# A change to a kernel

A Trainium2 kernel in Tile. Each change is traced through the code before it is run; then its result is given, and at the end why.

## The inputs

From the reference program:

~~~python
D_MODEL = 1024
BATCH = 1
SEQ = 256
DEPTH = 2
GRID_W = 64
CTX_LEN = 256
HEAD_DIM = 64
A_Q_HEADS = 8
A_KV_HEADS = 2
C_Q_HEADS = 8
C_KV_HEADS = 2
WINDOW = 128
BLOCK = 128
CONV_CH = D_MODEL // 2
CONV_K = 3
D_FF = 2816
N_BRANCH = 3
N_MOD = 9
ROPE_THETA = 10000.0
EPS = 1e-6
NEG_INF = -1e30
SCALE = HEAD_DIM ** -0.5
A_Q = A_Q_HEADS * HEAD_DIM
A_KV = A_KV_HEADS * HEAD_DIM
C_Q = C_Q_HEADS * HEAD_DIM
C_KV = C_KV_HEADS * HEAD_DIM
KV_SIZES = (A_KV, A_KV, C_KV, C_KV)
IN_SIZES = KV_SIZES + (A_Q, C_Q, CONV_CH, CONV_CH, CONV_CH)
KV_COLS = sum(KV_SIZES)
IN_COLS = sum(IN_SIZES)
kernel_name = 'hybrid_dit_parallel_mixers'
_drawn_inputs = setup_inputs
def setup_inputs(seed: int = 0) -> dict:
    key = jax.random.key(seed)
    ks = jax.random.split(key, 20)
    def nrm(k, shape, scale):
        return jax.random.normal(k, shape, jnp.float32) * scale
    return {
        'x': nrm(ks[0], (BATCH, SEQ, D_MODEL), 1.0),
        'c': nrm(ks[1], (BATCH, D_MODEL), 1.0),
        'ctx': nrm(ks[2], (BATCH, CTX_LEN, D_MODEL), 1.0),
        'c_ctx': nrm(ks[3], (D_MODEL,), 1.0),
        'w_ada': nrm(ks[4], (DEPTH, D_MODEL, N_MOD * D_MODEL), 0.5 * D_MODEL ** -0.5),
        'b_ada': nrm(ks[5], (DEPTH, N_MOD * D_MODEL), 0.02),
        'norm_g': 1.0 + nrm(ks[6], (DEPTH, 3, D_MODEL), 0.05),
        'ffn_w_gate': nrm(ks[7], (DEPTH, 2, D_MODEL, D_FF), D_MODEL ** -0.5),
        'ffn_w_up': nrm(ks[8], (DEPTH, 2, D_MODEL, D_FF), D_MODEL ** -0.5),
        'ffn_w_down': nrm(ks[9], (DEPTH, 2, D_FF, D_MODEL), D_FF ** -0.5),
        'w_in': nrm(ks[10], (DEPTH, D_MODEL, IN_COLS), D_MODEL ** -0.5),
        'qk_g': 1.0 + nrm(ks[11], (DEPTH, 4, HEAD_DIM), 0.05),
        'sink_a': nrm(ks[12], (DEPTH, A_Q_HEADS), 0.5),
        'conv_w': nrm(ks[13], (DEPTH, CONV_K, CONV_CH), CONV_K ** -0.5),
        'w_pa': nrm(ks[14], (DEPTH, A_Q, D_MODEL), A_Q ** -0.5),
        'w_pb': nrm(ks[15], (DEPTH, CONV_CH, D_MODEL), CONV_CH ** -0.5),
        'w_pc': nrm(ks[16], (DEPTH, C_Q, D_MODEL), C_Q ** -0.5),
        'w_gate': nrm(ks[17], (DEPTH, D_MODEL, N_BRANCH * D_MODEL), D_MODEL ** -0.5),
        'b_gate': nrm(ks[18], (DEPTH, N_BRANCH * D_MODEL), 0.02),
        'w_o': nrm(ks[19], (DEPTH, D_MODEL, D_MODEL), D_MODEL ** -0.5),
    }
def setup_inputs(seed=0):
    import zlib
    import numpy as np
    out = dict(_drawn_inputs(seed))
    spreads = {}
    factors = {'ctx': 2.978, 'qk_g': 8.0, 'sink_a': 8.0, 'b_gate': 8.0}
    for name, (base, spread) in spreads.items():
        noise = np.random.default_rng([zlib.crc32(name.encode()), seed]).standard_normal(out[name].shape)
        drawn = base * np.exp(spread * noise) if base else spread * noise
        out[name] = __import__('jax').numpy.asarray(drawn.astype(out[name].dtype))
    for name, factor in factors.items():
        out[name] = (out[name] * factor).astype(out[name].dtype)
    return out
~~~

## The kernel

This version passes the check below. Parts that the changes do not touch are left out, as marked.

~~~python
from contextlib import ExitStack
import concourse.bass as bass
from concourse import mybir
from concourse._compat import with_exitstack
F32 = mybir.dt.float32
F32R = mybir.dt.float32r
BF16 = mybir.dt.bfloat16
I32 = mybir.dt.int32
AF = mybir.ActivationFunctionType
ALU = mybir.AluOpType
AX = mybir.AxisListType
P = 128
D = 1024
KD = D // P
S = 256
T = 2 * S
DEPTH = 2
DFF = 2816
KF = DFF // P
NMOD = 9
NH = 8
HD = 64
CONV = 512
EPS = 1e-6
SCALE = HD ** -0.5
WB = 256
TAIL = 2
HEAD = 2
LAG_SQ, LAG_RSTD, LAG_MOD, LAG_QS, LAG_SM = 1.3, 2.0, 1.3, 6.5, 6.0
IDN, COS, SIN, MSK, BLK, CONST_COLS = 0, 128, 384, 640, 896, 898
class Queue:
    def __init__(self):
        self.now, self.count, self.steps = 0.0, 0, []
    def put(self, lag, tag, step):
        self.count += 1
        self.steps.append((self.now + lag, self.count, tag, step))
    def passed(self, span):
        self.now += span
        while self.steps and min(self.steps)[0] <= self.now:
            self.take(min(self.steps))
    def finish(self, *tags):
        while any(s[2] in tags for s in self.steps):
            self.take(min(s for s in self.steps if s[2] in tags))
    def take(self, step):
        self.steps.remove(step)
        step[3]()
@with_exitstack
def trunk(ctx, tc, x, c, ctxt, c_ctx, w_ada, b_ada, norm_g, ffn_w_gate, ffn_w_up, ffn_w_down,
          w_in, qk_g, sink_a, conv_w, w_pa, w_pb, w_pc, w_gate, b_gate, w_o, consts, out):
    nc = tc.nc
    const = ctx.enter_context(tc.tile_pool(name="const", bufs=1))
    act = ctx.enter_context(tc.tile_pool(name="act", bufs=1))
    rawp = ctx.enter_context(tc.tile_pool(name="rawp", bufs=3))
    wsp = ctx.enter_context(tc.tile_pool(name="wsp", bufs=3))
    small = ctx.enter_context(tc.tile_pool(name="small", bufs=2))
    acc_p = ctx.enter_context(tc.tile_pool(name="acc", bufs=4, space=bass.MemoryType.PSUM))
    aux_p = ctx.enter_context(tc.tile_pool(name="aux", bufs=4, space=bass.MemoryType.PSUM))
    def acc():
        return acc_p.tile([P, T], F32, tag="acc", name="acc")
    def aux():
        return aux_p.tile([P, T], F32, tag="aux", name="aux")
    def rows(ap):
        return ap.rearrange("(k p) -> k p", p=P)
    def load_rows(t, r0, ap, engine):
        k = ap.shape[0]
        engine.dma_start(out=t[r0:r0 + k, :], in_=ap)
        return r0 + k
    cst = const.tile([P, CONST_COLS], F32, name="cst")
    nc.sync.dma_start(out=cst[:, IDN:IDN + P], in_=consts[:, IDN:IDN + P])
    xp = ctx.enter_context(ExitStack())
    xin_p = xp.enter_context(tc.tile_pool(name="xin", bufs=2))
    xin = []
    for src in (x[0], ctxt[0]):
        t = xin_p.tile([P, 2, D], F32, tag="xin", name="xin")
# ... lines 75 to 77 left out
    ident = cst[:, IDN:IDN + P]
# ... lines 79 to 81 left out
    rb = xin_p.tile([P, P], F32, name="rb", bufs=1)
# ... lines 83 to 88 left out
    def vector_rows(i, engine):
        ri = xin_p.tile([P, P], F32, tag="rows", name="ri", bufs=2)
        r = load_rows(ri, 0, rows(b_ada[i]), engine)
        r = load_rows(ri, r, norm_g[i].rearrange("a (k p) -> (a k) p", p=P), engine)
        return ri, load_rows(ri, r, rows(b_gate[i]), engine)
    vl_rows = [vector_rows(0, nc.scalar)]
    ones = const.tile([P, P], F32, name="ones")
    nc.vector.memset(ones, 1.0)
    expo = const.tile([P, 4], F32, name="expo")
    nc.vector.memset(expo, -0.5)
    def transposed_rows(t, n, name):
        ps = aux()
        nc.tensor.transpose(ps[:, :n], t[:n, :], ident[:n, :n])
        v = const.tile([P, n], F32, name=name)
        nc.vector.tensor_copy(v, ps[:, :n])
        return v
    c32 = const.tile([P, KD, 32], F32, name="c32")
# ... lines 106 to 113 left out
    ident_b = const.tile([P, P], BF16, name="ident_b")
    mask_b = const.tile([P, 2, P], BF16, name="mask_b")
    sel = const.tile([P, 32], F32, name="sel")
    pick = const.tile([P, 2, 32], F32, name="pick")
    sink_t = const.tile([P, DEPTH, NH], F32, name="sink_t")
    nsink_t = const.tile([P, DEPTH, NH], F32, name="nsink_t")
    def load_rest():
        nc.sync.dma_start(out=cst[:, P:], in_=consts[:, P:])
        nc.sync.dma_start(
            out=sink_t.rearrange("p l h -> p (l h)"),
            in_=sink_a.rearrange("l h -> (l h)").unsqueeze(0).to_broadcast([P, DEPTH * NH]),
        )
        vl_rows.append(vector_rows(1, nc.sync))
    def make_rest():
        vl.append(transposed_rows(*vl_rows[1], "vl1"))
        nc.vector.tensor_copy(ident_b, ident)
        nc.vector.tensor_copy(mask_b, cst[:, MSK:MSK + 2 * P].rearrange("p (a b) -> p a b", a=2))
        nc.vector.memset(sel, 0.0)
        nc.vector.tensor_copy(sel[:, 0:2], blk2)
        nc.vector.memset(pick, 0.0)
        for v in range(2):
            nc.vector.memset(pick[:, v, v:v + 1], 1.0)
        nc.vector.tensor_scalar(out=nsink_t, in0=sink_t, scalar1=-1.0, scalar2=None, op0=ALU.mult)
    def b_ada_v(i, k0, n):
        return vl[i][:, k0:k0 + n]
    def norm_v(i, a):
        return vl[i][:, 72 + KD * a:72 + KD * (a + 1)]
    def b_gate_v(i, k):
        return vl[i][:, 96 + k:97 + k]
    def load(src, k0, kc, c0, ncols=WB):
        raw = rawp.tile([P, KD, WB], F32, tag="raw", name="raw")
        nc.sync.dma_start(
            out=raw[:, :kc, :ncols],
            in_=src[k0 * P:(k0 + kc) * P, c0:c0 + ncols].rearrange("(k p) f -> p k f", p=P),
        )
        return raw
    def split_w(raw, kc, cols):
        wh = wsp.tile([P, KD, P], F32R, tag="wh", name="wh")
        wl = wsp.tile([P, KD, P], F32R, tag="wl", name="wl")
        nc.scalar.activation(out=wh[:, :kc], in_=raw[:, :kc, cols], func=AF.Copy)
        nc.vector.tensor_tensor(
            out=wl[:, :kc], in0=raw[:, :kc, cols], in1=wh[:, :kc].bitcast(F32), op=ALU.subtract
        )
        return wh, wl
    def split_x(xh, xl, src):
        nc.scalar.activation(out=xh, in_=src, func=AF.Copy)
        nc.vector.tensor_tensor(out=xl, in0=src, in1=xh.bitcast(F32), op=ALU.subtract)
    queue = Queue()
    def mm_chunk(ps, w, x, k0, kc, kt, ts):
        wh, wl = w
        for k in range(kc):
            xh, xl = (t[:, ts] for t in x(k0 + k))
            first, last = k0 + k == 0, k0 + k == kt - 1
            nc.tensor.matmul(ps, wh[:, k, :], xh, start=first, stop=False)
            nc.tensor.matmul(ps, wh[:, k, :], xl, start=False, stop=False)
            nc.tensor.matmul(ps, wl[:, k, :], xh, start=False, stop=last)
            queue.passed(3 * (ts.stop - ts.start) / 2400)
    mods = {}
    ada_ps = {}
    def ada_start(i):
        mods[i] = const.tile([P, NMOD * KD, 2], F32, name=f"mods{i}")
    def ada_load(pool, i, a, kp):
        raw = pool.tile([P, KD, WB], F32, tag="adar", name="adar", bufs=6)
        c0 = a * D + kp * WB
        nc.sync.dma_start(out=raw, in_=w_ada[i][:, c0:c0 + WB].rearrange("(k p) f -> p k f", p=P))
        return raw
    def ada_part(raw, i, a, kp):
        ps = aux()
        for k in range(KD):
            r4 = raw[:, k].rearrange("p (m j r) -> p j m r", j=4, r=32)
            for j in range(4):
                nc.tensor.matmul(
                    ps[32 * j:32 * j + 32, :WB // 4], c32[:, k, :], r4[:, j], start=(k == 0), stop=(k == KD - 1)
                )
        ada_done(i, a, ps, 2 * kp, 2)
    def ada_done(i, a, ps, k0=0, n=KD):
        tt = small.tile([P, S], F32, tag="t1k", name="ada_t", bufs=2)
        nc.vector.transpose(out=tt[:, :32 * n], in_=ps[:, :32 * n])
        m = mods[i][:, KD * a + k0:KD * a + k0 + n, :]
        nc.vector.tensor_tensor(
            out=m, in0=tt[:, :32 * n].rearrange("p (m r) -> p m r", r=32)[:, :, 0:2],
            in1=b_ada_v(i, KD * a + k0, n).unsqueeze(2).to_broadcast([P, n, 2]), op=ALU.add,
        )
        if a % 3 == 1:
            nc.vector.scalar_tensor_tensor(
                out=m, in0=m, scalar=1.0,
                in1=norm_v(i, a // 3)[:, k0:k0 + n].unsqueeze(2).to_broadcast([P, n, 2]),
                op0=ALU.add, op1=ALU.mult,
            )
        elif a in (2, 8):
            nc.vector.tensor_scalar(out=m, in0=m, scalar1=0.5, scalar2=None, op0=ALU.mult)
    class Side:
        def __init__(self):
            self.todo, self.loaded, self.acc, self.full = [], [], None, None
        def load(self, pool):
            if self.todo:
                i, a, k = self.todo.pop(0)
                raw = pool.tile([P, D], F32, tag="adar", name="adar", bufs=2)
                nc.sync.dma_start(out=raw, in_=w_ada[i][k * P:(k + 1) * P, a * D:(a + 1) * D])
                self.loaded.append((i, a, k, raw))
        def add(self, pool):
            if not self.loaded:
                return
            i, a, k, raw = self.loaded.pop(0)
            if k == 0:
                self.acc = pool.tile([P, 2, D], F32, tag="adac", name="adac", bufs=1)
            for v in range(2):
                if k == 0:
                    nc.vector.tensor_scalar(
                        out=self.acc[:, v], in0=raw, scalar1=c32[:, k, v:v + 1], scalar2=None, op0=ALU.mult
                    )
                else:
                    nc.vector.scalar_tensor_tensor(
                        out=self.acc[:, v], in0=raw, scalar=c32[:, k, v:v + 1], in1=self.acc[:, v],
                        op0=ALU.mult, op1=ALU.add,
                    )
            if k == KD - 1:
                self.full = (i, a, self.acc)
        def rows(self):
            if self.full is None:
                return
            i, a, acc_t = self.full
            self.full = None
            ps = aux()
            for v in range(2):
                r4 = acc_t[:, v].rearrange("p (m j r) -> p j m r", j=4, r=32)
                for j in range(4):
                    nc.tensor.matmul(
                        ps[32 * j:32 * j + 32, :S], pick[:, v], r4[:, j], start=(v == 0), stop=(v == 1)
                    )
            ada_done(i, a, ps)
        def step(self, pool, n):
            for _ in range(n):
                self.rows()
                self.add(pool)
                self.load(pool)
        def flush(self, pool):
            while self.loaded or self.full:
                self.rows()
                self.add(pool)
    ada_side = Side()
    def mod_v(i, a, k, v):
        return mods[i][:, KD * a + k, v:v + 1]
    xT = act.tile([P, KD, T], F32, name="xT")
    ssq = act.tile([P, T], F32, name="ssq")
    def square(k, ts, fold):
        if k == 0:
            nc.scalar.activation(out=ssq[:, ts], in_=xT[:, k, ts], func=AF.Square)
            return None
        sq = small.tile([P, T], F32, tag="t2k", name="sq", bufs=4)[:, :ts.stop - ts.start]
        nc.scalar.activation(out=sq, in_=xT[:, k, ts], func=AF.Square)
        if fold is None:
            return sq
        fold.tensor_tensor(out=ssq[:, ts], in0=ssq[:, ts], in1=sq, op=ALU.add)
    def rsqrt(v, n):
        y = small.tile([P, 32], F32, tag="rs_y", name="rs_y")[:, :n]
        t = small.tile([P, 32], F32, tag="rs_t", name="rs_t")[:, :n]
        nc.vector.tensor_scalar(
            out=y.bitcast(I32), in0=v.bitcast(I32), scalar1=1, scalar2=None, op0=ALU.logical_shift_right
        )
        nc.vector.tensor_scalar(
            out=y.bitcast(I32), in0=y.bitcast(I32), scalar1=-1.0, scalar2=float(0x5F3759DF),
            op0=ALU.mult, op1=ALU.add,
        )
        for _ in range(3):
            nc.vector.scalar_tensor_tensor(out=t, in0=y, scalar=-0.5, in1=y, op0=ALU.mult, op1=ALU.mult)
            nc.vector.tensor_tensor(out=t, in0=t, in1=v, op=ALU.mult)
            nc.vector.scalar_tensor_tensor(out=y, in0=t, scalar=1.5, in1=y, op0=ALU.add, op1=ALU.mult)
        return y
    def new_h():
        return [act.tile([P, KD, T], F32R, tag=t, name=t) for t in ("hh", "hl")]
    def parts_of(h):
        return lambda k: (h[0][:, k], h[1][:, k])
    def rstd(sums):
        var = small.tile([P, 2], F32, tag="var", name="var")
        nc.vector.tensor_scalar(
            out=var, in0=sums, scalar1=1.0 / D, scalar2=EPS, op0=ALU.mult, op1=ALU.add
        )
        nc.gpsimd.tensor_tensor(out=var, in0=var, in1=expo[:, 0:2], op=ALU.pow)
        rr = small.tile([P, 2, P], F32, tag="t1k", name="rr", bufs=2)
        for t in range(2):
            nc.scalar.activation(out=rr[:, t, :], in_=ident, func=AF.Copy, scale=var[:, t:t + 1])
        return rr
    def spread_rows(rr):
        bc = aux()
        for t in range(2):
            nc.tensor.matmul(bc[:, t * P:(t + 1) * P], ones, rr[:, t, :], start=True, stop=True)
        return bc
    def norm(v, loose, i, a, h):
        st = aux()
        parts = [ssq[:, v * S:(v + 1) * S]] + loose
        for t in range(2):
            for e, sq in enumerate(parts):
                nc.tensor.matmul(
                    st[:, t:t + 1], sq[:, t * P:(t + 1) * P], ones[:, 0:1], start=(e == 0), stop=(e == len(parts) - 1)
                )
        rr = rstd(st[:, 0:2])
        ts = slice(v * S, (v + 1) * S)
        def spread():
            bc = spread_rows(rr)
            for e in range(KD // 2):
                queue.put(e * LAG_MOD, v, lambda k=2 * e: modulate(k, bc))
        def modulate(k, bc):
            u = small.tile([P, 2, S], F32, tag="t2k", name="u", bufs=4)
            nc.vector.tensor_tensor(
                out=u, in0=xT[:, k:k + 2, ts], in1=bc[:, :S].unsqueeze(1).to_broadcast([P, 2, S]), op=ALU.mult
            )
            scale, shift = ([mod_v(i, 3 * a + r, k + e, v) for e in range(2)] for r in (1, 0))
            nc.scalar.activation(out=u[:, 0], in_=u[:, 0], func=AF.Identity, scale=scale[0], bias=shift[0])
            nc.gpsimd.tensor_scalar(
                out=u[:, 1], in0=u[:, 1], scalar1=scale[1], scalar2=shift[1], op0=ALU.mult, op1=ALU.add
            )
            split_x(h[0][:, k:k + 2, ts], h[1][:, k:k + 2, ts], u)
        queue.put(LAG_RSTD, v, spread)
    def project(streams, tail, nm, chunk, i, a):
        plan = [(mb, streams) for mb in range(nm)]
        if len(streams) == 2 and tail is not None:
            plan = plan[:-TAIL] + [(mb, (v,)) for v in streams for mb in range(nm - TAIL, nm)]
        loose = {v: [] for v in streams}
        h = None
        for mb, st in plan:
            ts = slice(st[0] * S, (st[-1] + 1) * S)
            pm = chunk(mb, ts)
            for e in range(2):
                k = 2 * mb + e
                for v in st:
                    vs = slice(v * S, (v + 1) * S)
                    nc.vector.scalar_tensor_tensor(
                        out=xT[:, k, vs], in0=pm[e][:, vs], scalar=mod_v(i, a, k, v), in1=xT[:, k, vs],
                        op0=ALU.mult, op1=ALU.add,
                    )
                if tail is not None:
                    sq = square(k, ts, None if k == KD - 1 else nc.gpsimd)
                    if sq is not None:
                        loose[st[0]].append(sq)
            if tail is not None and mb == nm - 1:
                h = h or new_h()
                for v in st:
                    queue.put(LAG_SQ, v, lambda v=v: norm(v, loose[v], *tail, h))
        return h
    def ffn(i, f, h, streams, side, tail, first=None):
        x = parts_of(h)
        with tc.tile_pool(name="ffn", bufs=1) as fp:
            for f0, fn in ((0, 12), (12, 10)):
                g = [fp.tile([P, 12, T], F32R, tag=t, name=t) for t in ("gh", "gl")]
                for fb in range(0, fn, 2):
                    c0 = (f0 + fb) * P
                    given = f0 + fb == 0 and first is not None
                    if not given:
                        raws = [load(w[i, f], 0, KD, c0) for w in (ffn_w_gate, ffn_w_up)]
                    ws = []
                    parts = [(cc, streams) for cc in range(2)]
                    if f0 + fb == 0 and not given:
                        ws = [split_w(raw, KD, slice(0, P)) for raw in raws]
                        if len(streams) == 2:
                            parts = [(cc, (v,)) for v in streams for cc in range(HEAD)] + parts[HEAD:]
                    for cc, st in parts:
                        queue.finish(*st)
                        side(fp)
                        ts = slice(st[0] * S, (st[-1] + 1) * S)
                        fc = fb + cc
                        ps = first[cc] if given else [acc(), acc()]
                        for p, raw in () if given else zip(ps, raws):
                            w = ws.pop(0) if ws else split_w(raw, KD, slice(cc * P, (cc + 1) * P))
                            mm_chunk(p[:, ts], w, x, 0, KD, KD, ts)
                        sg = small.tile([P, T], F32, tag="t2k", name="sg", bufs=4)
                        nc.scalar.activation(out=sg[:, ts], in_=ps[0][:, ts], func=AF.Silu)
                        nc.vector.tensor_tensor(out=sg[:, ts], in0=ps[1][:, ts], in1=sg[:, ts], op=ALU.mult)
                        split_x(g[0][:, fc, ts], g[1][:, fc, ts], sg[:, ts])
                raws_d = {}
                def down(mb, ts, f0=f0, fn=fn, g=g, raws=raws_d):
                    if mb not in raws:
                        raws[mb] = fp.tile([P, 12, WB], F32, tag="rawd", name="rawd", bufs=2)
                        nc.sync.dma_start(
                            out=raws[mb][:, :fn],
                            in_=ffn_w_down[i, f][f0 * P:(f0 + fn) * P, mb * WB:(mb + 1) * WB].rearrange(
                                "(k p) f -> p k f", p=P),
                        )
                    pm = [acc(), acc()]
                    for k0 in (0, fn // 2):
                        side(fp)
                        for e in range(2):
                            w = split_w(raws[mb][:, k0:k0 + fn // 2], fn // 2, slice(e * P, (e + 1) * P))
                            mm_chunk(pm[e][:, ts], w, parts_of(g), k0, fn // 2, fn, ts)
                    return pm
                h = project(streams, tail if f0 else None, KD // 2, down, i, 6 * f + 2)
            ada_side.flush(fp)
        return h
    def mixer(i, h, streams, tail):
        both = len(streams) == 2
        n = S * len(streams)
        nt = n // P
        tl = slice(0, n)
        lat = slice(0, S)
        x = parts_of(h)
        with tc.tile_pool(name="mix", bufs=1) as mp, tc.tile_pool(name="mixt", bufs=2) as tp:
            kk = [mp.tile([P, 2, T], F32R, name=f"kk{b}") for b in range(2)]
            q2 = [mp.tile([P, 2, 4, P], F32R, name=f"q2{e}") for e in range(2)]
            for t in q2:
                nc.gpsimd.memset(t.bitcast(F32), 0.0)
            split_count = []
            vt = [mp.tile([P, 4, P], F32, name=f"vt{b}") for b in range(2)]
            rq = [mp.tile([P, 4, 4, 2], F32, name=f"rq{b}") for b in range(2)]
            def slot(dt=F32):
                return tp.tile([P, 4, T], dt, tag="slot", name="slot", bufs=7)
            def tmp():
                return tp.tile([P, T], F32, tag="tmp", name="tmp", bufs=3)
            def rope(dst, z):
                sh = tmp()
                nc.vector.stream_shuffle(
                    out=sh[:, lat], in_=z[:, lat], mask=list(range(16, 32)) + list(range(16))
                )
                nc.vector.tensor_tensor(out=sh[:, lat], in0=sh[:, lat], in1=sin_t, op=ALU.mult)
                nc.vector.tensor_tensor(out=z[:, lat], in0=z[:, lat], in1=cos_t, op=ALU.mult)
                nc.vector.tensor_tensor(out=dst, in0=z[:, lat], in1=sh[:, lat], op=ALU.add)
            zk, sqk = (slot().rearrange("p a (b s) -> p a b s", b=2) for _ in range(2))
            kT = slot()
            def keys(b, v, w):
                ts = slice(v * S, (v + 1) * S)
                pk = acc()
                mm_chunk(pk[:, ts], w, x, 0, KD, KD, ts)
                nc.scalar.activation(
                    out=zk[:, v, b], in_=pk[:, ts], func=AF.Copy, scale=qkg_v[:, i, 2 * b + 1:2 * b + 2]
                )
                nc.scalar.activation(out=sqk[:, v, b], in_=pk[:, ts], func=AF.Square)
                queue.put(LAG_SQ, "k", lambda: keys_rstd(b, v))
            def keys_rstd(b, v):
                st = aux()
                for t in range(2):
                    nc.tensor.matmul(
                        st[:, 2 * t:2 * t + 2], sqk[:, v, b, t * P:(t + 1) * P], blk2, start=True, stop=True
                    )
                var = small.tile([P, 4], F32, tag="vark", name="vark", bufs=4)
                nc.vector.tensor_scalar(
                    out=var, in0=st[:, 0:4], scalar1=1.0 / HD, scalar2=EPS, op0=ALU.mult, op1=ALU.add
                )
                nc.gpsimd.tensor_tensor(out=var, in0=var, in1=expo, op=ALU.pow)
                rr = sqk[:, v, b].rearrange("p (t j d) -> p t j d", t=2, j=2)
                nc.vector.tensor_copy(
                    rr, var.rearrange("p (t j) -> p t j", t=2).unsqueeze(3).to_broadcast([P, 2, 2, HD])
                )
                queue.put(LAG_RSTD, "k", lambda: keys_normed(b, v))
            def keys_normed(b, v):
                bc = aux()
                for t in range(2):
                    nc.tensor.matmul(
                        bc[:, t * P:(t + 1) * P], sqk[:, v, b, t * P:(t + 1) * P], ident, start=True, stop=True
                    )
                z = zk[:, v, b]
                if v == 0:
                    nc.vector.tensor_tensor(out=z, in0=z, in1=bc[:, lat], op=ALU.mult)
                    rope(kT[:, b, lat], z)
                else:
                    nc.vector.tensor_tensor(out=kT[:, b, S:T], in0=z, in1=bc[:, lat], op=ALU.mult)
                keys_left.remove((b, v))
                if not keys_left:
                    keys_split()
            def keys_split():
                k2 = slot(F32R)
                for b in range(2):
                    for j in range(2):
                        pr, po = (slice(HD * e, HD * (e + 1)) for e in (j, 1 - j))
                        split_x(kk[b][pr, j, :], k2[pr, b, :], kT[pr, b, :])
                        nc.gpsimd.dma_start(out=kk[b][po, j, :], in_=k2[pr, b, :])
            def values(b):
                pv = acc()
                mm_chunk(pv, split_w(raws[b], KD, slice(P, 2 * P)), x, 0, KD, KD, slice(0, T))
                zv = tmp()
                nc.scalar.activation(out=zv, in_=pv, func=AF.Copy)
                queue.put(LAG_SQ, "a", lambda: values_turned(b, zv))
            def values_turned(b, zv):
                tv = aux()
                for t in range(4):
                    nc.tensor.transpose(tv[:, t * P:(t + 1) * P], zv[:, t * P:(t + 1) * P], ident)
                nc.vector.tensor_copy(vt[b].rearrange("p t d -> p (t d)"), tv)
            raws = [load(w_in[i], 0, KD, b * WB) for b in range(2)]
            ws = [split_w(raws[b], KD, slice(0, P)) for b in range(2)]
            keys_left = [(b, v) for v in range(2) for b in range(2)]
            queue.finish(0)
            for b in range(2):
                keys(b, 0, ws[b])
            ws = [split_w(raws[b], KD, slice(0, P)) for b in range(2)]
            queue.finish(1)
            for b in range(2):
                keys(b, 1, ws[b])
            for b in range(2):
                values(b)
            qT, sqs, raw_q = {}, {}, {}
            def queries(b, cc):
# ... lines 503 to 505 left out
                if e == 0:
                    raw = rawp.tile([P, KD, WB], F32, tag="raw", name="raw")
                    for hf in range(2):
                        q0 = 512 + 512 * b + 256 * hf + 128 * pb
                        nc.sync.dma_start(
                            out=raw[:, :, hf * P:(hf + 1) * P],
                            in_=w_in[i][:, q0:q0 + P].rearrange("(k p) f -> p k f", p=P),
                        )
                    raw_q[b] = raw.rearrange("p k (h e d) -> p k h e d", h=2, e=2)
                wh = wsp.tile([P, KD, P], F32R, tag="wh", name="wh")
                wl = wsp.tile([P, KD, P], F32R, tag="wl", name="wl")
                w4 = [w.rearrange("p k (h d) -> p k h d", h=2) for w in (wh, wl)]
                nc.scalar.activation(out=w4[0], in_=raw_q[b][:, :, :, e, :], func=AF.Copy)
                nc.vector.tensor_tensor(
                    out=w4[1], in0=raw_q[b][:, :, :, e, :], in1=w4[0].bitcast(F32), op=ALU.subtract
                )
                pq = acc()
                mm_chunk(pq[:, tl], (wh, wl), x, 0, KD, KD, tl)
                g = qkg_v[:, i, 2 * b:2 * b + 1]
                zq = tmp()
                nc.scalar.activation(out=zq[:, lat], in_=pq[:, lat], func=AF.Copy, scale=g)
                if both:
                    nc.scalar.activation(out=qT[b][:, cc, S:T], in_=pq[:, S:T], func=AF.Copy, scale=g)
                nc.scalar.activation(out=sqs[b][:, cc, tl], in_=pq[:, tl], func=AF.Square)
                rope(qT[b][:, cc, lat], zq)
                if cc == 3:
                    queue.put(LAG_SQ, "a", lambda: queries_sums(b))
            def queries_sums(b):
                pst = aux()
                for cc in range(4):
                    nc.tensor.matmul(
                        pst[32 * cc:32 * cc + 32, tl], sel, sqs[b][:, cc, tl], start=True, stop=True
                    )
                sts = tmp()
                nc.scalar.activation(out=sts[:, tl], in_=pst[:, tl], func=AF.Copy)
                queue.put(LAG_SQ, "a", lambda: queries_rstd(b, sts))
            def queries_rstd(b, sts):
# ... lines 543 to 545 left out
                varq = small.tile([P, 32], F32, tag="varq", name="varq", bufs=1)
# ... lines 547 to 560 left out
            def queries_split(b, t):
                cols = slice(t * P, (t + 1) * P)
                qs = tp.tile([P, 2, 4, P], F32R, tag="qs", name="qs", bufs=2)
                ql = q2[len(split_count) % 2]
                split_count.append(t)
                for j in range(2):
                    pr, po = (slice(HD * e, HD * (e + 1)) for e in (j, 1 - j))
                    split_x(qs[pr, j], ql[pr, j], qT[b][pr, :, cols])
                    nc.gpsimd.dma_start(out=qs[po, j], in_=qs[pr, j])
                return qs, ql
            def keys_of(t):
                return (0, T) if t < 2 else (S, S)
            def softmax(b, t, j, qs):
# ... lines 574 to 576 left out
                sm = small.tile([P, 4], F32, tag="sm", name="sm")
                nm = small.tile([P, 4], F32, tag="nm", name="nm")
# ... lines 579 to 610 left out
                if b == 0:
                    es = small.tile([P, 4], F32, tag="es", name="es")
# ... lines 613 to 622 left out
            def turned(t, pe):
                pt = slot()
                for kc in range(keys_of(t)[1] // P):
                    px = aux()
                    for cc in range(4):
                        nc.tensor.transpose(
                            px[:, cc * P:(cc + 1) * P], pe[:, cc, kc * P:(kc + 1) * P], ident
                        )
                    nc.scalar.activation(out=pt[:, kc, :], in_=px, func=AF.Copy)
                return pt
# ... lines 633 to 647 left out
            def attend(at, j):
                pe = softmax(*blocks[at], j, units[at])
                queue.put(LAG_SM, "a", lambda: attended(at, j, pe))
# ... lines 651 to 702 left out
            def merge(br, o, w_p, parts=None):
                for mb in range(KD // 2):
                    rg = load(w_gate[i], 0, KD, br * D + mb * WB)
                    rp = rawp.tile([P, KD, WB], F32, tag="raw", name="raw")
# ... lines 707 to 718 left out
                    for e in range(2):
# ... lines 720 to 732 left out
                        else:
                            nc.vector.tensor_tensor(out=sg, in0=pp[:, tl], in1=sg, op=ALU.mult)
                            nc.vector.tensor_tensor(out=mg, in0=mg, in1=sg, op=ALU.add)
                        if parts is not None:
                            if m % 4 == 0:
                                parts.append([slot(F32R), slot(F32R)])
                            mh, ml = parts[m // 4]
                            split_x(mh[:, m % 4, tl], ml[:, m % 4, tl], mg)
            merge(1, ob, w_pb[i])
            parts = []
            for b in range(2):
                o = [slot(F32R), slot(F32R)]
                split_x(o[0][:, :, tl], o[1][:, :, tl], qT[b][:, :, tl])
                merge(2 * b, o, (w_pa, w_pc)[b][i], parts if b else None)
            raws = {}
            def output(mb, ts):
                if mb not in raws:
                    raws[mb] = load(w_o[i], 0, KD, mb * WB)
                pm = [acc(), acc()]
                for e in range(2):
                    mm_chunk(
                        pm[e][:, ts], split_w(raws[mb], KD, slice(e * P, (e + 1) * P)),
                        lambda k: (parts[k // 4][0][:, k % 4], parts[k // 4][1][:, k % 4]), 0, KD, KD, ts,
                    )
                return pm
            return project(streams, tail, KD // 2, output, i, 5)
    h = new_h()
    ada_start(0)
    wb0 = (ffn_w_gate[0, 0], ffn_w_up[0, 0])
    raw0 = [rawp.tile([P, KD, WB], F32, tag="raw", name="raw") for _ in range(2)]
    adar = {}
    def load_half(hf):
        for raw, w in zip(raw0, wb0):
            nc.sync.dma_start(
                out=raw[:, 4 * hf:4 * hf + 4],
                in_=w[4 * hf * P:4 * (hf + 1) * P, 0:WB].rearrange("(k p) f -> p k f", p=P),
            )
    for kp in range(KD // 2):
# ... lines 771 to 774 left out
    junk = xin_p.tile([P, D], F32, name="junk", bufs=1)
    un = []
    for v in range(2):
        ss = xin_p.tile([P, 2], F32, tag="ss", name="ss")
        for t in range(2):
            nc.scalar.activation(out=junk, in_=xin[v][:, t, :], func=AF.Square, accum_out=ss[:, t:t + 1])
        for kp in range(KD // 2):
            ps = aux()
            for e in range(2):
                for t in range(2):
                    k = 2 * kp + e
                    c0 = e * S + t * P
                    nc.tensor.transpose(ps[:, c0:c0 + P], xin[v][:, t, k * P:(k + 1) * P], ident)
            to = xT[:, 2 * kp:2 * kp + 2, v * S:(v + 1) * S]
            of = ps.rearrange("p (e s) -> p e s", e=2)
            if v == 0:
                nc.vector.tensor_copy(to, of)
            else:
                nc.scalar.activation(out=to, in_=of, func=AF.Copy)
        bc = spread_rows(rstd(ss))
        if v == 0:
            vl.append(transposed_rows(*vl_rows[0], "vl0"))
        for kp in range(KD // 2):
            u = xin_p.tile([P, 2, S], F32, tag="xu", name="xu", bufs=8)
            nc.vector.tensor_tensor(
                out=u, in0=xT[:, 2 * kp:2 * kp + 2, v * S:(v + 1) * S],
                in1=bc[:, :S].unsqueeze(1).to_broadcast([P, 2, S]), op=ALU.mult,
            )
            un.append(u)
    first = [[acc() for _ in range(2)] for _ in range(2)]
    ws0 = {}
    def split_half(p, hf):
        wh, wl = (
            wsp.tile([P, KD, P], F32R, tag=t, name=t).rearrange("p k f -> p (k f)").rearrange(
                "p (k f) -> p k f", k=4)
            for t in ("wh", "wl")
        )
        split_x(wh, wl, raw0[p][:, 4 * hf:4 * hf + 4])
        ws0[p] = wh, wl
    for kp in range(KD // 2):
        for a in (1, 0):
# ... lines 816 to 818 left out
        for v in range(2):
            u = un[v * KD // 2 + kp]
            ts = slice(v * S, (v + 1) * S)
            hh, hl = (t[:, 2 * kp:2 * kp + 2, ts] for t in h)
            for e in range(2):
                scale, shift = (mod_v(0, r, 2 * kp + e, v) for r in (1, 0))
                nc.scalar.activation(out=hh[:, e], in_=u[:, e], func=AF.Identity, scale=scale, bias=shift)
                nc.vector.tensor_scalar(
                    out=u[:, e], in0=u[:, e], scalar1=scale, scalar2=shift, op0=ALU.mult, op1=ALU.add
                )
            nc.vector.tensor_tensor(out=hl, in0=u, in1=hh.bitcast(F32), op=ALU.subtract)
        if kp % 2 == 0:
            for p in range(2):
                split_half(p, kp // 2)
        for k in (2 * kp, 2 * kp + 1):
            for cc in range(2):
                for p in range(2):
                    wh, wl = (t[:, k % 4, cc * P:(cc + 1) * P] for t in ws0[p])
                    ps = first[cc][p]
                    nc.tensor.matmul(ps, wh, h[0][:, k], start=(k == 0), stop=False)
                    nc.tensor.matmul(ps, wh, h[1][:, k], start=False, stop=False)
                    nc.tensor.matmul(ps, wl, h[0][:, k], start=False, stop=(k == KD - 1))
    make_rest()
    xp.close()
    ada_side.todo = [(0, a, k) for a in range(2, NMOD) for k in range(KD)]
    def side(first, end, *per):
        calls = []
        def run(pool):
            n = len(calls)
            calls.append(0)
            if first <= n < end:
                ada_side.step(pool, per[n % len(per)])
        return run
    for i in range(DEPTH):
        last = i == DEPTH - 1
        st = (0,) if last else (0, 1)
        if last:
            assert not ada_side.todo
            ada_side.todo = [(i, a, k) for a in range(5, NMOD) for k in range(KD)]
        h = ffn(
            i, 0, h, (0, 1), side(4, 34, 1, 2) if i else side(4, 34, 2), (i, 1), None if i else first
        )
        if last:
            assert not ada_side.todo
        h = mixer(i, h, st, (i, 2))
        if not last:
            ada_start(i + 1)
            ada_side.todo = [(i + 1, a, k) for a in range(5) for k in range(KD)]
        h = ffn(i, 1, h, st, side(4, 34, 1, 2), None if last else (i + 1, 0))
    with tc.tile_pool(name="xout", bufs=1) as op:
        for t in range(2):
            ot = op.tile([P, D], F32, name=f"ot{t}")
            for g in range(2):
                ps = aux()
                for e in range(4):
                    k = 4 * g + e
                    nc.tensor.transpose(ps[:, e * P:(e + 1) * P], xT[:, k, t * P:(t + 1) * P], ident)
                if t == 0:
                    nc.vector.tensor_copy(ot[:, g * 512:(g + 1) * 512], ps)
                else:
                    nc.scalar.activation(out=ot[:, g * 512:(g + 1) * 512], in_=ps, func=AF.Copy)
            nc.sync.dma_start(out=out[0, t * P:(t + 1) * P, :], in_=ot)
def shape_constants():
    import numpy as np
    cst = np.zeros((P, CONST_COLS), np.float32)
    cst[:, IDN:IDN + P] = np.eye(P, dtype=np.float32)
    half = HD // 2
    inv = np.float32(10000.0) ** (-np.arange(0, half, 2, dtype=np.float32) / np.float32(half))
    tok = np.arange(S)
    row, col = (tok // 64).astype(np.float32), (tok % 64).astype(np.float32)
    for p in range(P):
        d = p % HD
        ang = (row if d < half else col) * inv.astype(np.float32)[d % 16]
        sign = np.float32(-1.0 if d % half < 16 else 1.0)
        cst[p, COS:COS + S] = np.cos(ang)
        cst[p, SIN:SIN + S] = sign * np.sin(ang)
        cst[p, BLK + p // HD] = 1.0
    q, k = np.arange(P)[:, None], np.arange(P)[None, :]
    cst[:, MSK:MSK + P] = np.where(k > q, np.float32(-1e30), np.float32(0))
    cst[:, MSK + P:MSK + 2 * P] = np.where(q > k, np.float32(-1e30), np.float32(0))
    return cst
_INS = ["x", "c", "ctx", "c_ctx", "w_ada", "b_ada", "norm_g", "ffn_w_gate", "ffn_w_up", "ffn_w_down",
        "w_in", "qk_g", "sink_a", "conv_w", "w_pa", "w_pb", "w_pc", "w_gate", "b_gate", "w_o"]
def kernel(**inputs):
    import numpy as _np
    import concourse.bacc as _bacc
    import concourse.tile as _tile
    from concourse.bass_utils import run_bass_kernel_spmd as _run
    nc = _bacc.Bacc("TRN2", target_bir_lowering=False, num_devices=1)
    arrays, args = {}, []
    for name in _INS:
        a = _np.ascontiguousarray(inputs[name])
        arrays[f"in_{name}_dram"] = a
        args.append(nc.dram_tensor(f"in_{name}_dram", a.shape, mybir.dt.from_np(a.dtype), kind="ExternalInput").ap())
    cst = shape_constants()
    arrays["consts_dram"] = cst
    args.append(nc.dram_tensor("consts_dram", cst.shape, F32, kind="ExternalInput").ap())
    args.append(nc.dram_tensor("out_0_dram", (1, S, D), F32, kind="ExternalOutput").ap())
    with _tile.TileContext(nc) as tc:
        trunk(tc, *args)
    r = _run(nc, [arrays], core_ids=[0])
    return r.results[0]["out_0_dram"]
~~~

## The check

Each version is built for the chip and then run in the instruction-level simulator with its race detector on. The run must end, and the outputs must be finite and agree with the reference within bounds. A version can fail by a data race, a semaphore race, a deadlock, NaN or inf, wrong values, a read of memory that it has not written, or a refusal by the build. The simulator fills memory that was never written with NaN and refuses most reads of bytes that still belong to an earlier tile. Tile gives a tile its slot at its first write; tiles of one tag take their slots in the order in which the code first writes them, while other ready work may be reordered; a deadlock over slots is found when the kernel is built. The race detector takes semaphore waits and drains, with what follows from them, as order. Queue order serves between TensorE's matmuls and transposes, except in the row-tile case below; on another engine it does not order a compute instruction's write after an earlier compute instruction's read, whatever the distance. It also counts as data races, when nothing orders them, two engines on one PSUM bank and 32-partition quadrant, reads included; two matmuls from different row tiles of one tiling mode into one bank and quadrant; and two Pool instructions in which different Q7 cores both read or both write the same 16 partitions, the cores being counted from each operand's start partition. A wait on an engine's compute instruction covers its earlier compute instructions. Most reads of SBUF or PSUM bytes last written under another tensor's name are refused, padding included.

## Change 1, to the kernel above

~~~diff
--- before.py
+++ after.py
@@ -315,17 +315,31 @@
                 queue.put(e * LAG_MOD, v, lambda k=2 * e: modulate(k, bc))
         def modulate(k, bc):
             u = small.tile([P, 2, S], F32, tag="t2k", name="u", bufs=4)
-            nc.vector.tensor_tensor(
-                out=u, in0=xT[:, k:k + 2, ts], in1=bc[:, :S].unsqueeze(1).to_broadcast([P, 2, S]), op=ALU.mult
-            )
-            scale, shift = ([mod_v(i, 3 * a + r, k + e, v) for e in range(2)] for r in (1, 0))
-            nc.scalar.activation(out=u[:, 0], in_=u[:, 0], func=AF.Identity, scale=scale[0], bias=shift[0])
-            nc.gpsimd.tensor_scalar(
-                out=u[:, 1], in0=u[:, 1], scalar1=scale[1], scalar2=shift[1], op0=ALU.mult, op1=ALU.add
-            )
-            split_x(h[0][:, k:k + 2, ts], h[1][:, k:k + 2, ts], u)
+            hh, hl = (t[:, k:k + 2, ts] for t in h)
+            for e in range(2):
+                scale, shift = (mod_v(i, 3 * a + r, k + e, v) for r in (1, 0))
+                nc.vector.scalar_tensor_tensor(
+                    out=u[:, e], in0=xT[:, k + e, ts], scalar=scale, in1=bc[:, :S], op0=ALU.mult, op1=ALU.mult
+                )
+                nc.scalar.activation(out=hh[:, e], in_=u[:, e], func=AF.Identity, bias=shift)
+            for e in range(2):
+                nc.vector.scalar_tensor_tensor(
+                    out=hl[:, e], in0=u[:, e], scalar=mod_v(i, 3 * a, k + e, v), in1=hh[:, e].bitcast(F32),
+                    op0=ALU.add, op1=ALU.subtract,
+                )
         queue.put(LAG_RSTD, v, spread)
-    def project(streams, tail, nm, chunk, i, a):
+    def to_tokens(mb):
+        ps = aux()
+        for t in range(2):
+            for e in range(2):
+                c0 = t * WB + e * P
+                nc.tensor.transpose(ps[:, c0:c0 + P], xT[:, 2 * mb + e, t * P:(t + 1) * P], ident)
+        ot = small.tile([P, 2, WB], F32, tag="t2k", name="ot", bufs=4)
+        nc.vector.tensor_copy(ot, ps.rearrange("p (t f) -> p t f", t=2))
+        nc.sync.dma_start(
+            out=out[0][:, mb * WB:(mb + 1) * WB].rearrange("(t p) f -> p t f", p=P), in_=ot
+        )
+    def project(streams, tail, nm, chunk, i, a, done=None):
         plan = [(mb, streams) for mb in range(nm)]
         if len(streams) == 2 and tail is not None:
             plan = plan[:-TAIL] + [(mb, (v,)) for v in streams for mb in range(nm - TAIL, nm)]
@@ -346,11 +360,43 @@
                     sq = square(k, ts, None if k == KD - 1 else nc.gpsimd)
                     if sq is not None:
                         loose[st[0]].append(sq)
+            if done is not None:
+                if mb == nm - 1:
+                    queue.finish("o")
+                    done(mb)
+                else:
+                    queue.put(LAG_SQ, "o", lambda mb=mb: done(mb))
             if tail is not None and mb == nm - 1:
                 h = h or new_h()
                 for v in st:
                     queue.put(LAG_SQ, v, lambda v=v: norm(v, loose[v], *tail, h))
         return h
+    def split_part(raw, hf):
+        wh, wl = (
+            wsp.tile([P, KD, P], F32R, tag=t, name=t).rearrange("p k f -> p (k f)").rearrange(
+                "p (k f) -> p k f", k=KD // 2)
+            for t in ("wh", "wl")
+        )
+        split_x(wh, wl, raw[:, 4 * hf:4 * hf + 4])
+        return wh, wl
+    def products(ps, w, x, k, cc, ts):
+        wh, wl = (t[:, k % 4, cc * P:(cc + 1) * P] for t in w)
+        xh, xl = (t[:, ts] for t in x(k))
+        nc.tensor.matmul(ps[:, ts], wh, xh, start=(k == 0), stop=False)
+        nc.tensor.matmul(ps[:, ts], wh, xl, start=False, stop=False)
+        nc.tensor.matmul(ps[:, ts], wl, xh, start=False, stop=(k == KD - 1))
+        queue.passed(3 * (ts.stop - ts.start) / 2400)
+    def head_unit(pss, raws, x, ts):
+        ws = [split_part(raw, 0) for raw in raws]
+        for k in range(4):
+            for cc in range(2):
+                for p in range(2):
+                    products(pss[cc][p], ws[p], x, k, cc, ts)
+        for p in range(2):
+            w = split_part(raws[p], 1)
+            for k in range(4, KD):
+                for cc in range(2):
+                    products(pss[cc][p], w, x, k, cc, ts)
     def ffn(i, f, h, streams, side, tail, first=None):
         x = parts_of(h)
         with tc.tile_pool(name="ffn", bufs=1) as fp:
@@ -363,17 +409,24 @@
                         raws = [load(w[i, f], 0, KD, c0) for w in (ffn_w_gate, ffn_w_up)]
                     ws = []
                     parts = [(cc, streams) for cc in range(2)]
-                    if f0 + fb == 0 and not given:
+                    made = {}
+                    if given:
+                        made = {(cc, streams): first[cc] for cc in range(2)}
+                    elif f0 + fb == 0 and len(streams) == 2:
                         ws = [split_w(raw, KD, slice(0, P)) for raw in raws]
-                        if len(streams) == 2:
-                            parts = [(cc, (v,)) for v in streams for cc in range(HEAD)] + parts[HEAD:]
+                        parts = [(cc, (v,)) for v in streams for cc in range(HEAD)] + parts[HEAD:]
+                    elif f0 + fb == 0:
+                        pss = [[acc() for _ in range(2)] for _ in range(2)]
+                        made = {(cc, streams): pss[cc] for cc in range(2)}
+                        queue.finish(*streams)
+                        head_unit(pss, raws, x, slice(streams[0] * S, streams[-1] * S + S))
                     for cc, st in parts:
                         queue.finish(*st)
                         side(fp)
                         ts = slice(st[0] * S, (st[-1] + 1) * S)
                         fc = fb + cc
-                        ps = first[cc] if given else [acc(), acc()]
-                        for p, raw in () if given else zip(ps, raws):
+                        ps = made.get((cc, st)) or [acc(), acc()]
+                        for p, raw in () if made else zip(ps, raws):
                             w = ws.pop(0) if ws else split_w(raw, KD, slice(cc * P, (cc + 1) * P))
                             mm_chunk(p[:, ts], w, x, 0, KD, KD, ts)
                         sg = small.tile([P, T], F32, tag="t2k", name="sg", bufs=4)
@@ -396,7 +449,10 @@
                             w = split_w(raws[mb][:, k0:k0 + fn // 2], fn // 2, slice(e * P, (e + 1) * P))
                             mm_chunk(pm[e][:, ts], w, parts_of(g), k0, fn // 2, fn, ts)
                     return pm
-                h = project(streams, tail if f0 else None, KD // 2, down, i, 6 * f + 2)
+                h = project(
+                    streams, tail if f0 else None, KD // 2, down, i, 6 * f + 2,
+                    to_tokens if f0 and tail is None else None,
+                )
             ada_side.flush(fp)
         return h
     def mixer(i, h, streams, tail):
@@ -865,19 +921,6 @@
             ada_start(i + 1)
             ada_side.todo = [(i + 1, a, k) for a in range(5) for k in range(KD)]
         h = ffn(i, 1, h, st, side(4, 34, 1, 2), None if last else (i + 1, 0))
-    with tc.tile_pool(name="xout", bufs=1) as op:
-        for t in range(2):
-            ot = op.tile([P, D], F32, name=f"ot{t}")
-            for g in range(2):
-                ps = aux()
-                for e in range(4):
-                    k = 4 * g + e
-                    nc.tensor.transpose(ps[:, e * P:(e + 1) * P], xT[:, k, t * P:(t + 1) * P], ident)
-                if t == 0:
-                    nc.vector.tensor_copy(ot[:, g * 512:(g + 1) * 512], ps)
-                else:
-                    nc.scalar.activation(out=ot[:, g * 512:(g + 1) * 512], in_=ps, func=AF.Copy)
-            nc.sync.dma_start(out=out[0, t * P:(t + 1) * P, :], in_=ot)
 def shape_constants():
     import numpy as np
     cst = np.zeros((P, CONST_COLS), np.float32)
~~~

### Trace

1. Hunks in order.
 - `modulate`: the three-engine form becomes two DVE `scalar_tensor_tensor` passes and one ACT Identity per half. It touches `u` (tag t2k, 4 slots), `bc` (aux bank), `xT`, `mods` and `h`.
 - `to_tokens` (new): one aux bank, one t2k tile `ot`, and a DMA to a column block of `out`.
 - `project`: new argument `done` and queue tag "o".
 - `split_part`, `products`, `head_unit` (new): wsp tags wh and wl (3 slots each), plus four acc banks.
 - `ffn`: dictionary `made` replaces the `given` tests; a single-stream head goes to `head_unit`; `project` receives `to_tokens`.
 - End of trunk: the xout block is removed.

2. `modulate`, arithmetic. The old value was (x·bc)·scale + shift. The new one is `u = (xT * scale) * bc`, then `hh = Identity(u + shift)` and `hl = (u + shift) - hh`. Rows: `mod_v(i, 3*a + r, ...)` for r in (1, 0) gives scale then shift, and `mod_v(i, 3 * a, k + e, v)` in the second loop is r=0, the shift again. With a=2, k=6, e=1 the rows are 7 for scale and 6 for shift, column 7, as before. The generator is unpacked at once, so `e` is current. Only fp32 rounding order moves.

3. `modulate`, operand legality. Does the first `scalar_tensor_tensor` take two PSUM tensors? `in0=xT[:, k + e, ts]` is SBUF [128,256], `in1=bc[:, :S]` is PSUM [128,256], and the scalar is an SBUF [128,1] column. The Trainium skill's PSUM page allows one PSUM tensor input to a VectorE instruction, and there is exactly one. The second has `u[:, e]` and `hh[:, e].bitcast(F32)`, both SBUF starting at partition 0, so no quadrant mismatch arises. Outputs: `hl` is F32R, written by VectorE as the old subtract in `split_x` did; `hh` is F32R from ACT Identity, the form used at the first `h` fill. Shapes are [128,256] throughout.

4. `modulate`, order and slots. For e=0, DVE writes `u[:,0]` and ACT reads it into `hh[:,0]`; e=1 follows. Then DVE reads `u[:,0]` and `hh[:,0]`, a dependence on ACT that is visible in the operands, so the framework emits the wait. `u` is no longer rewritten in place, so there is no later write to order against ACT's read. Every half of `u` is written before it is read. A slot of t2k returns after all accessors, ACT and DVE. `bc` is read by two DVE instructions instead of one, and by no other engine, so its bank sees TensorE writes and then DVE reads, ordered by data. The GpSimd instruction left with its own wait; nothing else consumed it.

5. `to_tokens`, indices. For mb=0: t=0,e=0 goes to columns 0–127, t=0,e=1 to 128–255, t=1,e=0 to 256–383, t=1,e=1 to 384–511. That fills one 2 KiB bank completely. Each transpose turns `xT[:, 2*mb+e, t*P:(t+1)*P]` (feature by token) into token by feature. `ot[p, t, f]` thus holds token t·128+p and feature mb·256+f, with f = e·128 + offset. The destination `out[0][:, mb*WB:(mb+1)*WB].rearrange("(t p) f -> p t f", p=P)` agrees. The partition stays in dim 0 on the SBUF side. For mb=3 the columns are 768–1023. The four blocks are disjoint and cover all 1024 columns and 256 tokens.

6. `done`: can a block be skipped, or be read too early? Only `f0 and tail is None` passes it; that holds in the last ffn at f0=12. The i=0 second ffn has tail (1,0), and first ffns have (i,1). The plan is mb 0..3 with streams (0,). After mb's two `xT` updates, mb 0, 1 and 2 are put with tag "o"; `mb=mb` binds each. At mb=3, `queue.finish("o")` drains what is left and `done(3)` runs directly. All four run after the f0=12 addition, with the f0=0 addition earlier still. Tokens 0–255 of `xT` are all that is read. Nothing writes them later.

7. Queued transposes land between matmuls of open accumulations. Could `start` clear another group's bits? Each transpose writes an aux bank, while the open groups lie in acc banks; the PSUM page confines the clear to the one bank. The DVE copy out of aux follows the transposes by data. t2k in this stage carries only `sg` and `ot`: `tail is None` means no `sq`, and all `u` were drained at the ffn head. Four slots, each freed by its DMA or its last reader, leave no cycle. `ot` is 2·256·4 = 2048 bytes, the same as `sg`.

8. `head_unit`, reach. `f0 + fb == 0` with one stream happens only at i=1, f=1. `pss` names four acc tiles, exactly the four slots; their first writes come at k=0 in the order [0][0], [0][1], [1][0], [1][1]. Does anything inside ask for a fifth acc before they retire? `queue.finish(*streams)` runs norm, spread and modulate beforehand, using aux only; `queue.passed` then has no tag-0 step left. Earlier acc tiles (the mixer output) are read by DVE updates already written. `attended` and others are partly left out, so their drains cannot be read here, but their use ends before the mixer's merges.

9. `head_unit`, weights. `split_part(raw, 0)` views [128,8,128] as [128,4,256] and fills it whole from `raw[:, 0:4]`, for p=0 and p=1: two of three wh slots. After k=0..3, p=0's second half takes the third slot; p=1's takes the first, whose reader (p=0, k≤3) has already been issued. No cycle. `products` at k=5, cc=1 takes `wh[:, 1, 128:256]`, that is raw row 5 and columns 128–255. Correct. `start` is true at k=0 only on the first of three products, `stop` at k=7 on the last. Each bank gets k ascending: 0..3, then 4..7.

10. `ffn` consumption. Keys `(cc, streams)` match `parts` entries `(cc, (0,))`, so `made.get` returns `pss[cc]` = gate and up, in the order of `raws`. `() if made` then skips the second multiplication, and does not touch `raws` in the `given` case, where it is unset. At fb=2, `made` is again empty and `zip(ps, raws)` runs. For two streams ungiven, `ws` and `parts` are as before. The side counter still gets one call per part.

11. Removed block: its pool and transposes go, and every element of `out` is now written by step 5. No wait elsewhere leaned on it.

12. Weighing. No fault was met. The riskiest new access is the four-bank head, which takes every acc slot; it is closed by `queue.finish(*streams)` ahead of `head_unit` and by `() if made`. Next is the new F32R output of `scalar_tensor_tensor`, closed by legal operands in step 3. The forecast is that the version passes.

Verdict before the run: it passes the check (chance of passing: 88 in 100).

### Result

The version passed the check. It also gave the right result on a Trainium2 chip.

## Why change 1 passed

A near version read memory that it had not written, or went out of bounds:

~~~text
RuntimeError: Attempt to read data for sbuf tensor hh_15836 (id: 1740) accessed memory that's potentially conflicting with
  - hh_12421 (line 284, id: 1363)
~~~

From that version to this one:

~~~diff
--- before.py
+++ after.py
@@ -419,4 +419,5 @@
                         pss = [[acc() for _ in range(2)] for _ in range(2)]
                         made = {(cc, streams): pss[cc] for cc in range(2)}
+                        queue.finish(*streams)
                         head_unit(pss, raws, x, slice(streams[0] * S, streams[-1] * S + S))
                     for cc, st in parts:
~~~

The place most likely to break is the single-stream head of the last `ffn`. There `head_unit` multiplies by `h` before the `for cc, st in parts:` loop reaches its `queue.finish(*st)`. `project` only creates `hh` and `hl` with `new_h()` and queues `norm`; `spread` and the four `modulate` steps are queued after it, all under tag 0. Until those steps run, no instruction has written the new `hh`.

The added `queue.finish(*streams)` runs the whole chain, because its loop repeats while any step with that tag remains. Every `modulate` is therefore emitted before the first `products` call. In the kernel before the change, `queue.finish(*st)` came before `mm_chunk`, which protected the same reads.

The near version lacks only this line. Its message says that a read of `hh_15836` met bytes of `hh_12421`. The read is likely the first head matmul, and the older name likely the mixer's `hh` of that layer: `act` has `bufs=1`, so both share one slot. The deciding rule comes from the check and the message: most reads of bytes last written under another tensor's name are refused, this one among them. That the emission order in `Queue` sets who writes first comes from the code.

The trace in hindsight. The forecast was right. Step 8 decided it: "`queue.finish(*streams)` runs norm, spread and modulate beforehand". It used this to show that no fifth `acc` tile is asked for, and did not say that the new `hh` and `hl` would otherwise be read unwritten.

Step 12 is false where it says of the head "which takes every acc slot; it is closed by `queue.finish(*streams)`": that line frees no `acc` slot; it emits the writes of `hh` and `hl`. The slots come free through the earlier readers of those banks. Other indices and counts recount correctly. Step 8 leaned on left-out mixer lines for earlier `acc` use; the pass settles that for the build.

To carry over. When a change moves matmuls ahead of a loop that begins by draining a queue of deferred producers, check that the same drain now stands before the moved reads, for every tag that writes their operands.
